# A change to a kernel

A Trainium2 kernel in raw Bass. Each change is traced through the code before it is run; then its result is given, and at the end why.

## The inputs

From the reference program:

~~~python
D_MODEL = 1024
BATCH = 1
SEQ = 128
DEPTH = 2
DEC_BATCH = 1
DEC_SEQ = 256
PAST_LEN = 128
GRID_W = 64
BLOCK_Q = 128
ROPE_BASE = 10000.0
EPS = 1e-6
N_BRANCH = 4
BRANCH_WIDTH = D_MODEL // 2
A_HEAD_DIM = 64
A_HEADS = BRANCH_WIDTH // A_HEAD_DIM
A_KV_HEADS = 2
B_GROUPS = 4
B_GROUP_DIM = BRANCH_WIDTH // B_GROUPS
B_CHUNK = 128
C_HEADS = 4
C_HEAD_DIM = BRANCH_WIDTH // C_HEADS
C_CHUNK = 128
D_HEADS = 4
D_VDIM = BRANCH_WIDTH // D_HEADS
D_HALF_DIM = D_VDIM // 2
PEER_HEADS = 8
PEER_NKEYS = 128
PEER_EXPERTS = PEER_NKEYS * PEER_NKEYS
PEER_QDIM = 256
PEER_TOPK = 16
PEER_BLOCK = 128
ALPHA = (2 * DEPTH) ** 0.25
BETA = (8 * DEPTH) ** -0.25
IN_WIDTH = sum(IN_SPLITS)
IN_SPLIT_POINTS = tuple(int(p) for p in np.cumsum(IN_SPLITS)[:-1])
kernel_name = 'hybrid_flow_backbone_step'
F32 = jnp.float32
~~~

The reference program's inputs, by name, type and shape:

~~~text
x_prompt: float32 [1, 128, 1024]
x_sample: float32 [1, 256, 1024]
cache_a_k: float32 [1, 2, 128, 2, 64]
cache_a_v: float32 [1, 2, 128, 2, 64]
cache_d_k: float32 [1, 2, 128, 4, 2, 64]
cache_d_v: float32 [1, 2, 128, 4, 128]
state_c_C: float32 [1, 2, 2, 4, 128, 128]
state_c_n: float32 [1, 2, 2, 4, 128]
state_c_m: float32 [1, 2, 2, 4]
c: float32 [1, 1024]
c_ctx: float32 [1024]
w_mod: float32 [2, 1024, 6144]
b_mod: float32 [2, 6144]
w_in: float32 [2, 1024, 9488]
attn_qk_gain: float32 [2, 2, 64]
gmlp_ws: float32 [2, 4, 128, 128]
gmlp_b: float32 [2, 4, 128]
mlstm_gate_bias: float32 [2, 2, 2, 4]
mlstm_gn: float32 [2, 4, 128]
diff_lambda: float32 [2, 4, 64]
diff_gn: float32 [2, 4, 128]
w_branch: float32 [2, 4, 512, 1024]
w_out: float32 [2, 1024, 1024]
ln_g: float32 [2, 2, 1024]
ln_b: float32 [2, 2, 1024]
peer_wq: float32 [2, 1024, 2048]
peer_keys: float32 [2, 8, 2, 128, 128]
peer_u: float32 [2, 16384, 1024]
peer_v: float32 [2, 16384, 1024]
~~~

## The kernel

This version passes the check below. Parts that the changes do not touch are left out, as marked.

~~~python
import math
from contextlib import ExitStack
import concourse.bass as bass
from concourse import mybir
DM = 1024
DEPTH = 2
P = 128
TILES = 3
T = TILES * P
KC = DM // P
BW = DM // 2
AH, AG, AD = 8, 2, 64
CH, CD = 4, 128
DH, DD, DV = 4, 64, 128
# ... lines 15 to 17 left out
PH, PKEYS, PTOP, PQ = 8, 128, 16, 128
EXPERTS = PKEYS * PKEYS
PICKS = PH * PTOP
# ... lines 21 to 44 left out
MERGE_ORDER = (0, 3, 1, 2)
MERGES = [(n, j) for n in MERGE_ORDER for j in range(KC)]
GAP = 2
C_FILL = [MERGES[GAP * g:GAP * (g + 1)] for g in range(2 * len(C_UNITS))]
LAST_MERGES = MERGES[GAP * 2 * len(C_UNITS):]
# ... lines 50 to 58 stand in the diff
    return out
def tensor_jobs():
    out = mod_jobs(0)
    for l in range(DEPTH):
        out += [("xT", l, t, hf) for t in range(TILES) for hf in range(2)]
# ... lines 64 to 66 left out
        for i in range(len(A_UNITS) + LAG_V):
# ... lines 68 to 71 left out
            if i >= LAG_V and (i - LAG_V) % AH == 0:
                out.append(("oA", l, (i - LAG_V) // AH))
# ... lines 74 to 107 left out
        out += [("out", l, hf, t) for hf in range(2) for t in range(TILES)]
        for t in range(TILES):
            out += [("x2T", l, t, 0), ("x2T", l, t, 1)]
        for t in range(TILES):
# ... lines 112 to 122 stand in the diff
    for j in jobs:
        if j[0] in HELD:
            b = HELD[j[0]][held % 2]
# ... lines 126 to 131 left out
    return out
N_PARAMS = 16
# ... lines 134 to 140 stand in the diff
            out += [(("wg", l, n, 0), ("gate", l, n, 3)), (("wb", l, n), ("br", l, n, 7)),
                    (("wg", l, n, 1), ("gate", l, n, 7))]
        out += [(("out", l, hf), ("out", l, hf, TILES - 1)) for hf in range(2)]
# ... lines 144 to 150 stand in the diff
          mlstm_gn, diff_lambda, diff_gn, w_branch, w_out, ln_g, ln_b, peer_wq, peer_keys, peer_u,
          peer_v, consts, y_prompt, y_sample, new_a_k, new_a_v, new_d_k, new_d_v, new_c_C, new_c_n,
          new_c_m):
    f32, u32 = mybir.dt.float32, mybir.dt.uint32
    ALU, ACT, X = mybir.AluOpType, mybir.ActivationFunctionType, mybir.AxisListType.X
    ctx = ExitStack()
    with ctx:
# ... lines 158 to 160 left out
        def sem(name):
            if name not in named:
                named[name] = ctx.enter_context(nc.semaphore(name))
            return named[name]
        x = sb("x", TILES * DM).rearrange("p (t d) -> p t d", t=TILES)
        hT = sb("hT", KC * T).rearrange("p (c t) -> p c t", c=KC)
        ring = sb("ring", RING * SLOT_W).rearrange("p (s n) -> p s n", s=RING)
        work = sb("work", 3076)
        cst = sb("cst", 1024 + 32)
        pars = sb("pars", 1180)
        states = sb("states", 2 * 2 * CH * (CD + 1))
# ... lines 172 to 197 left out
        merged = arena[:, d_at:d_at + KC * T].rearrange("p (c t) -> p c t", c=KC)
# ... lines 199 to 204 left out
        qTp = take(16 * T).rearrange("p (b t) -> p b t", b=16)
        keysT = take(16 * P).rearrange("p (b k) -> p b k", b=16)
        S = take(16 * PKEYS).rearrange("p (b k) -> p b k", b=16)
        cand = take(2048)
# ... lines 209 to 214 stand in the diff
        diag = work[:, 0:512].rearrange("p (h s) -> p h s", h=CH)
        kws = diag
        Mx = work[:, 512:1024].rearrange("p (h s) -> p h s", h=CH)
        Wc = work[:, 1024:1536].rearrange("p (h s) -> p h s", h=CH)
        WT = work[:, 1536:2048].rearrange("p (h s) -> p h s", h=CH)
        ND = work[:, 2048:2048 + CH * (CD + 1)].rearrange("p (h e) -> p h e", h=CH)
        tmp = work[:, 2564:2564 + 512]
        kd_flat = kTD.rearrange("p g k -> p (g k)")
        sg = kd_flat[:, 0:2 * T].rearrange("p (s k) -> p s k", s=2)
# ... lines 224 to 230 stand in the diff
        rope_cs = cst[:, 768:1024].rearrange("p (a t d) -> p a t d", a=2, t=2)
        iota16 = cst[:, 1024:1040]
# ... lines 233 to 242 left out
        c_state = states[:, 0:2 * SW].rearrange("p (a h e) -> p a h e", a=2, h=CH)
        c_new = states[:, 2 * SW:4 * SW].rearrange("p (a h e) -> p a h e", a=2, h=CH)
        modcol = small[:, 0:128].rearrange("p (l a c n) -> p l a c n", l=DEPTH, a=4, c=KC)
        silu_c = small[:, 128:144].rearrange("p (c n) -> p c n", c=KC)
        sig_c = small[:, 144:160].rearrange("p (c n) -> p c n", c=KC)
# ... lines 248 to 264 left out
        idx_slot = sb("idx_slot", 2 * SLOTS, u32).rearrange("p (a s) -> p a s", a=2)
# ... lines 266 to 269 left out
        tops = states[:, 0:256].rearrange("p (b k) -> p b k", b=16)
        ixs_u = states[:, 256:512].bitcast(u32).rearrange("p (b k) -> p b k", b=16)
        ixs_f = states[:, 512:768].rearrange("p (b k) -> p b k", b=16)
        best = states[:, 768:896].rearrange("p (h k) -> p h k", h=PH)
        pos = states[:, 896:1024].bitcast(u32).rearrange("p (h k) -> p h k", h=PH)
        pos_p = states[:, 1024:1152].bitcast(u32).rearrange("p (h k) -> p h k", h=PH)
# ... lines 276 to 284 stand in the diff
        turn = turns(jobs)
        filled = [sem(f"bank{i}_filled") for i in range(8)]
        emptied = [sem(f"bank{i}_emptied") for i in range(8)]
        loads = weight_loads()
        load_at = {key: i for i, (key, _) in enumerate(loads)}
        slot_loaded = [sem(f"weights{i}_loaded") for i in range(RING)]
        def wait_filled(eng, *job):
            b, k = turn[job]
            eng.wait_ge(filled[b], k + 1)
            return bank[b]
        def wait_emptied(eng, *job):
            b, k = turn[job]
            eng.wait_ge(emptied[b], k + 1)
        def empties(eng, ins, *job):
            b, k = turn[job]
            ins.then_inc(emptied[b], 1)
            eng.wait_ge(emptied[b], k + 1)
        def slot(eng, *key):
            i = load_at[key]
            if eng is not None:
                eng.wait_ge(slot_loaded[i % RING], 16 * (i // RING + 1))
            return ring[:, i % RING, :]
        def n_of(l, t):
            return l * TILES + t
        block = ctx.enter_context(nc.Block())
        @block.sync
        def _(sp):
# ... lines 312 to 314 left out
            def load(key):
                i = load_at[key]
                if i >= RING:
                    wait_filled(sp, *loads[i - RING][1])
                dst = ring[:, i % RING, :]
                kind, l = key[0], key[1]
# ... lines 321 to 330 stand in the diff
                    _, s, w = BLOCKS[key[2]]
                    sp.dma_start(dst[:, 0:KC * w].rearrange("p (c n) -> p c n", c=KC),
                                 w_in[l, :, s:s + w].rearrange("(c p) n -> p c n", p=P))\
                      .then_inc(slot_loaded[i % RING], 16)
                    return
                elif kind == "wg":
                    s = C_GATES + key[2] * DM + key[3] * 512
                    src = w_in[l, :, s:s + 512]
                elif kind == "wb":
                    sp.dma_start(dst.rearrange("p (c n) -> p c n", c=4),
                                 w_branch[l, key[2]].rearrange("(c p) n -> p c n", p=P))\
                      .then_inc(slot_loaded[i % RING], 16)
                    return
                elif kind == "out":
                    src = w_out[l, :, key[2] * 512:(key[2] + 1) * 512]
                elif kind == "q":
                    src = peer_wq[l, :, key[2] * 512:(key[2] + 1) * 512]
                else:
                    sp.dma_start(dst[:, 0:16 * PQ].rearrange("p (b d) -> p b d", b=16),
                                 peer_keys[l].rearrange("h a k d -> k (h a) d")).then_inc(slot_loaded[i % RING], 16)
                    return
                sp.dma_start(dst.rearrange("p (c n) -> p c n", c=KC), src.rearrange("(c p) n -> p c n", p=P))\
                  .then_inc(slot_loaded[i % RING], 16)
# ... lines 354 to 360 stand in the diff
                    load(("proj", l, b))
                if l:
                    sp.wait_ge(sem("x_final"), n_of(l - 1, TILES - 1) + 1)
                pl = sem("params_loaded")
                sp.dma_start(gains, attn_qk_gain[l].rearrange("a d -> (a d)").partition_broadcast(P)).then_inc(pl, 16)
                sp.dma_start(cg_bias, mlstm_gate_bias[l].rearrange("a b h -> (a b h)").partition_broadcast(P)).then_inc(pl, 16)
                sp.dma_start(lam_v, diff_lambda[l].rearrange("a d -> (a d)").partition_broadcast(P)
                             .rearrange("p (a b d) -> p a b d", a=2, b=2)).then_inc(pl, 16)
                sp.dma_start(gn, mlstm_gn[l].rearrange("h d -> (h d)").partition_broadcast(P)).then_inc(pl, 16)
                sp.dma_start(dgn, diff_gn[l].rearrange("h d -> (h d)").partition_broadcast(P)).then_inc(pl, 16)
# ... lines 371 to 375 left out
                sp.dma_start(m_lat.rearrange("p a h -> p (a h)"),
                             state_c_m[0, l].rearrange("a h -> (a h)").partition_broadcast(P)).then_inc(pl, 16)
# ... lines 378 to 383 left out
                for b in range(RING, len(BLOCKS)):
                    load(("proj", l, b))
                for n in MERGE_ORDER:
                    load(("wg", l, n, 0))
# ... lines 388 to 394 stand in the diff
                sp.dma_start(gl1[:, 2, :], ln_g[l, 0].partition_broadcast(P)).then_inc(g1, 16)
                sp.dma_start(gl1[:, 3, :], ln_b[l, 0].partition_broadcast(P)).then_inc(g1, 16)
                for hf in range(2):
                    load(("out", l, hf))
# ... lines 399 to 415 stand in the diff
                sp.wait_ge(sem("x_final"), n_of(DEPTH - 1, t) + 1)
                sp.dma_start(y_sample[0, (t - 1) * P:t * P, :], x[:, t, :]).then_inc(sem("y_stored"), 16)
            sp.wait_ge(sem("y_stored"), 48)
        @block.tensor
        def _(pe):
            at = [0]
            def begin(*job):
                assert jobs[at[0]] == job, (jobs[at[0]], job)
                at[0] += 1
                b, k = turn[job]
                if k:
                    pe.wait_ge(emptied[b], k)
                return bank[b]
            def done(ins, *job):
                ins.then_inc(filled[turn[job][0]], 1)
            def transposes(job, srcs):
                out = begin(*job)
# ... lines 433 to 444 stand in the diff
                        wait_emptied(pe, "mod", l, j)
                        for i in range(4):
                            last = pe.matmul(out[:, 2 * i:2 * i + 2], m_stage[:, j % 2, i * P:(i + 1) * P],
                                             ident[0:2, 0:2], start=True, stop=True)
                        done(last, "mcol", l, j)
            pe.wait_ge(sem("consts_loaded"), 16)
            pe.wait_ge(sem("silu_ready"), 1)
            modulation(0)
            for l in range(DEPTH):
                if l == 0:
                    pe.wait_ge(sem("x_loaded"), 32)
                for t in range(TILES):
                    if l:
                        pe.wait_ge(sem("x_final"), n_of(l - 1, t) + 1)
                    for hf in range(2):
                        transposes(("xT", l, t, hf), [x[:, t, (4 * hf + i) * P:(4 * hf + i + 1) * P] for i in range(4)])
# ... lines 461 to 494 left out
                for t in range(TILES):
                    pe.wait_ge(sem("qa_ready"), n_of(l, t) + 1)
# ... lines 497 to 505 left out
                for i in range(n_a + LAG_V):
                    if i < n_a:
                        t, h = A_UNITS[i]
                        k0, nk = KEY_SLOTS[t][0] * P, len(KEY_SLOTS[t]) * P
                        half = slice(64 * (h % 2), 64 * (h % 2) + 64)
# ... lines 511 to 532 left out
                for t in range(TILES):
                    pe.wait_ge(sem("qd_ready"), n_of(l, t) + 1)
# ... lines 535 to 542 left out
                for i in range(n_d + LAG_V):
                    if i < n_d:
                        t, h = D_UNITS[i]
                        k0, nk = KEY_SLOTS[t][0] * P, len(KEY_SLOTS[t]) * P
                        for j in range(2):
                            half = slice(64 * j, 64 * j + 64)
# ... lines 549 to 572 left out
                for t in range(TILES):
                    pe.wait_ge(sem("vn_ready"), n_of(l, t) + 1)
# ... lines 575 to 657 left out
                for t in range(TILES):
                    pe.wait_ge(sem("x_mid"), n_of(l, t) + 1)
                    for hf in range(2):
                        transposes(("x2T", l, t, hf), [x[:, t, (4 * hf + i) * P:(4 * hf + i + 1) * P] for i in range(4)])
                for t in range(TILES):
                    for hf in range(2):
                        wait_emptied(pe, "x2T", l, t, hf)
                        transposes(("h2", l, t, hf), [hT[:, 4 * hf + i, t * P:(t + 1) * P] for i in range(4)])
                for j in range(2 * PH):
                    wq = slot(pe, "q", l, j // 4).rearrange("p (c n) -> p c n", c=KC)
                    out = begin("q", l, j)
                    for k in range(KC):
                        last = pe.matmul(out[:, 0:T], wq[:, k, (j % 4) * P:(j % 4 + 1) * P], hT[:, k, :],
                                         start=k == 0, stop=k == KC - 1)
# ... lines 672 to 677 left out
                for j in range(2 * PH):
                    wait_emptied(pe, "q", l, j)
                for t in range(TILES):
                    for i in range(4):
                        out = begin("sc", l, t, i)
                        for k in range(4):
# ... lines 684 to 691 stand in the diff
            steps = [0]
            def step(ins):
                ins.then_inc(sem("act_steps"), 1)
                steps[0] += 1
                act.wait_ge(sem("act_steps"), steps[0])
            def copy_out(job, dst, width=512, scale=None):
                src = wait_filled(act, *job)[:, 0:width]
                if len(dst.shape) == 3:
                    src = src.rearrange("p (a b) -> p a b", a=dst.shape[1])
                if scale is None:
# ... lines 702 to 709 stand in the diff
                    job = ("proj", l, b, t)
                    if name == "cg":
                        copy_out(job, cg[:, t, :], 16)
                    elif name == "ck":
                        copy_out(job, ck[:, t, :], 512, CD ** -0.5)
                    elif name == "cv":
                        copy_out(job, cv[:, t, :, 0:CD])
                    elif name == "co":
                        src = wait_filled(act, *job)
                        empties(act, act.activation(co[:, t, :], src, ACT.Sigmoid), *job)
                    else:
                        copy_out(job, {"aq": aq, "akv": akv, "dq": dq, "dk": dk, "dv": dv, "bu": bu,
                                       "bv": bv, "cq": cq}[name][:, t, :], w)
                def merge(n, j):
# ... lines 724 to 727 left out
                    empties(act, act.activation(sg[:, j % 2, :], src[:, 0:T], ACT.Sigmoid), "gate", l, n, j)
# ... lines 729 to 731 left out
                copy_out(("wsT", l), wsT)
                for t in range(TILES):
# ... lines 734 to 739 stand in the diff
                    nk = len(KEY_SLOTS[t]) * P
                    if i >= 6:
# ... lines 742 to 744 left out
                    step(act.activation(pr[:, i % 6, 0:nk], src[:, 0:nk], ACT.Exp, bias=negm[:, i:i + 1],
                                        scale=AD ** -0.5, accum_out=sums[:, i:i + 1]))
                    act.sem_inc(emptied[turn["sA", l, i][0]], 1)
# ... lines 748 to 752 left out
                for t in range(TILES):
                    copy_out(("qTD", l, t), qTD[:, :, t * P:(t + 1) * P])
                for s in range(4):
                    copy_out(("kTD", l, s), kTD[:, :, s * P:(s + 1) * P])
# ... lines 757 to 760 left out
                for i in range(n_d + LAG_T):
                    if i < n_d:
# ... lines 763 to 768 left out
                        for j in range(2):
                            act.wait_ge(sem("d_negmax"), 2 * (l * n_d + i) + j + 1)
                            src = wait_filled(act, "sD", l, i, j)
                            step(act.activation(pr[:, (2 * i + j) % 6, 0:nk], src[:, 0:nk], ACT.Exp,
                                                bias=negm[:, 2 * i + j:2 * i + j + 1], scale=DD ** -0.5,
                                                accum_out=sums[:, 2 * i + j:2 * i + j + 1]))
                            act.sem_inc(emptied[turn["sD", l, i, j][0]], 1)
# ... lines 776 to 802 left out
                for u, (t, a) in enumerate(C_UNITS):
# ... lines 804 to 818 left out
                    for p2 in range(2):
                        src = wait_filled(act, "num", l, u, p2).rearrange("p (h e) -> p h e", h=2)[:, :, 0:CD + 1]
                        empties(act, act.copy(ND[:, 2 * p2:2 * p2 + 2, :], src), "num", l, u, p2)
                    for n, j in C_FILL[2 * u + 1]:
                        merge(n, j)
                for t in range(TILES):
                    copy_out(("yT", l, 2, t), yT[2][:, :, t * P:(t + 1) * P])
# ... lines 826 to 828 left out
                for t in range(TILES):
                    for hf in range(2):
                        copy_out(("h2", l, t, hf), h2[:, t, hf * 512:(hf + 1) * 512])
                for j in range(2 * PH):
                    copy_out(("q", l, j), qTp[:, j, :], T)
                for i in range(4):
# ... lines 835 to 847 stand in the diff
        @block.vector
        def _(v):
            steps = [0]
            def step(ins):
                ins.then_inc(sem("vec_steps"), 1)
                steps[0] += 1
                v.wait_ge(sem("vec_steps"), steps[0])
# ... lines 855 to 859 left out
            def bc(ap, shape, axis):
                return ap.unsqueeze(axis).to_broadcast(shape)
            def rope(src, n, t):
# ... lines 863 to 870 left out
                step(v.tensor_tensor(s3, s3, bc(rope_cs[:, 0, t, :], [P, n, 64], 1), ALU.mult))
                step(v.tensor_tensor(src, src, tmp[:, 0:n * 64], ALU.add))
            def rms_heads(src, n, d):
                s3 = src.rearrange("p (n d) -> p n d", n=n)
                step(v.tensor_tensor(tmp[:, 0:n * d], src, src, ALU.mult))
                step(v.tensor_reduce(ms[:, 0:n], tmp[:, 0:n * d].rearrange("p (n d) -> p n d", n=n), X, ALU.add))
                step(v.tensor_scalar(ms[:, 0:n], ms[:, 0:n], 1.0 / d, EPS, ALU.mult, ALU.add))
                inv_sqrt(n)
                step(v.tensor_tensor(s3, s3, bc(rs[:, 0:n], [P, n, d], 2), ALU.mult))
            def modulate(job, l, t, hf, which):
                src = wait_filled(v, *job)
                cond = 0 if t == 0 else 1
                for i in range(4):
                    k = 4 * hf + i
                    last = v.tensor_scalar(hT[:, k, t * P:(t + 1) * P], src[:, i * P:(i + 1) * P],
# ... lines 886 to 909 stand in the diff
                step(last)
                step(v.bn_aggr(aggr[:, 0, :], stats[:, 0:2, :].rearrange("p a s -> p (a s)")))
                step(v.tensor_scalar(ms[:, 0:1], aggr[:, 0, 1:2], EPS, None, ALU.add))
                inv_sqrt(1)
                step(v.tensor_scalar(xt, xt, aggr[:, 0, 0:1], rs[:, 0:1], ALU.subtract, ALU.mult))
                step(v.tensor_tensor(xt, xt, lg, ALU.mult))
                step(v.tensor_tensor(xt, xt, lb, ALU.add))
            v.memset(small[:, 468:472], 0.0)
# ... lines 918 to 924 stand in the diff
                    for hf in range(2):
                        modulate(("xT", l, t, hf), l, t, hf, 0)
# ... lines 927 to 930 left out
                step(v.tensor_reduce(lam_e, tmp[:, 0:128].rearrange("p (a d) -> p a d", a=2), X, ALU.add))
                v.sem_inc(sem("lam_sums"), 1)
                for t in range(TILES):
# ... lines 934 to 936 left out
                    step(v.tensor_tensor(q3, q3, bc(gains[:, 0, :], [P, AH, AD], 1), ALU.mult))
# ... lines 938 to 1018 left out
                        empties(v, v.tensor_copy(yD[:, t, :], bank[turn["oD", l, t][0]]), "oD", l, t)
# ... lines 1020 to 1066 left out
                def merge(n, j):
                    wait_emptied(v, "gate", l, n, j)
                    src = wait_filled(v, "br", l, n, j)[:, 0:T]
                    dst = merged[:, j, :] if n == MERGE_ORDER[0] else prod
# ... lines 1071 to 1080 left out
                for u, (t, a) in enumerate(C_UNITS):
# ... lines 1082 to 1097 left out
                    if u in C_UPDATES:
                        dst = m_lat[:, a, :] if t else m_out[:, a, :]
# ... lines 1100 to 1173 left out
                for hf in range(2):
                    cols = slice(hf * 512, (hf + 1) * 512)
                    for t in range(TILES):
                        src = wait_filled(v, "out", l, hf, t)
                        empties(v, v.tensor_tensor(z, src, gl1[:, 0 if t == 0 else 1, cols], ALU.mult),
                                "out", l, hf, t)
                        step(v.scalar_tensor_tensor(out=x[:, t, cols], in0=x[:, t, cols], scalar=ALPHA, in1=z,
                                                    op0=ALU.mult, op1=ALU.add))
                        v.sem_inc(sem("x_mixed"), 1)
                for t in range(TILES):
                    layer_norm(x[:, t, :], gl1[:, 2, :], gl1[:, 3, :])
                    v.sem_inc(sem("x_mid"), 1)
                for t in range(TILES):
# ... lines 1187 to 1193 stand in the diff
                    r3 = rep.rearrange("p (b k) -> p b k", b=16)
                    for b in range(16):
                        last = v.max(tops[:, b, 0:8], S[:, b, :])
                    step(last)
                    for b in range(16):
                        v.max_index(ixs_u[:, b, 0:8], tops[:, b, 0:8], S[:, b, :])
                        last = v.match_replace(r3[:, b, :], tops[:, b, 0:8], S[:, b, :], -3.0e38)
                    step(last)
                    v.sem_inc(sem("scores_used"), 1)
# ... lines 1203 to 1225 left out
                    for h in range(PH):
                        last = v.max_index(pos[:, h, 8:16], best[:, h, 8:16], q3[:, h, :])
                    step(last)
                    r4 = rep.rearrange("p (h a b) -> p h a b", h=PH, a=PTOP)
                    x4 = ixs_f.rearrange("p (h a) k -> p h a k", a=2)
                    for a, dst in ((0, e_a), (1, e_b)):
# ... lines 1232 to 1236 left out
                        step(v.tensor_tensor(r4, bc(pos_f, [P, PH, PTOP, PTOP], 3),
                                             iota16.unsqueeze(1).unsqueeze(1).to_broadcast([P, PH, PTOP, PTOP]),
                                             ALU.is_equal))
# ... lines 1240 to 1246 stand in the diff
                    v.sem_inc(sem("gate_args"), 1)
                    v.wait_ge(sem("gate_exps"), n + 1)
# ... lines 1249 to 1254 stand in the diff
                    with v.Fori(0, ROUNDS // 2) as k:
                        for half in range(2):
                            c8 = k * 2 + half
                            for j in range(SLOTS):
                                v.wait_ge(sem(f"row{j}_loaded"), (c8 + (2 * n * ROUNDS + 1)) * 16)
                                v.tensor_tensor_reduce(out=rows[:, j, :], in0=rows[:, j, :], in1=h2[:, t, :],
                                                       scale=1.0, scalar=0.0, op0=ALU.mult, op1=ALU.add,
                                                       accum_out=dots[:, half, j:j + 1])\
                                 .then_inc(sem("rows_free"), 1)
                            v.wait_ge(sem("rows_free"), c8 * SLOTS + (used0 + 2 * SLOTS))
                            v.tensor_copy(act_a[:, bass.ds(c8 * SLOTS, SLOTS)], dots[:, half, :])\
# ... lines 1266 to 1275 stand in the diff
                             .then_inc(sem("coefs_ready"), 1)
                            v.wait_ge(sem("coefs_ready"), c8 + (n * ROUNDS + 1))
                            for j in range(SLOTS):
                                v.wait_ge(sem(f"row{j}_loaded"), (c8 + (2 * n * ROUNDS + ROUNDS + 1)) * 16)
                                v.scalar_tensor_tensor(out=acc, in0=rows[:, j, :], scalar=coefs[:, half, j:j + 1],
                                                       in1=acc, op0=ALU.mult, op1=ALU.add)\
                                 .then_inc(sem("rows_free"), 1)
                                v.wait_ge(sem("rows_free"), c8 * SLOTS + (used0 + PICKS + SLOTS + j + 1))
                    v.wait_ge(sem("gl2_loaded"), 16 * (4 * l + (3 if t == 0 else 4)))
                    step(v.tensor_tensor(acc, acc, gl2[:, 0, :], ALU.mult))
                    step(v.scalar_tensor_tensor(out=x[:, t, :], in0=x[:, t, :], scalar=ALPHA, in1=acc,
# ... lines 1287 to 1294 stand in the diff
            def powers(count):
                for _ in range(count):
# ... lines 1297 to 1314 stand in the diff
                wait_emptied(g, "proj", l, BLK["akv"], 0)
                kv = sem("kv_stored")
# ... lines 1317 to 1322 left out
                powers(2 * TILES)
# ... lines 1324 to 1328 left out
                with nc.allow_non_contiguous_dma("one column of the states"):
                    for a in range(2):
                        g.dma_start(new_c_n[0, l, a].rearrange("h d -> d h"), c_new[:, a, :, CD]).then_inc(st, 16)
                g.dma_start(new_c_m[0, l].rearrange("a h -> (a h)").unsqueeze(0),
                            m_out[0:1].rearrange("p a h -> p (a h)")).then_inc(st, 16)
                powers(TILES)
                powers(TILES)
                for t in range(TILES):
                    n = n_of(l, t)
                    g.wait_ge(sem("idx_ready"), n + 1)
# ... lines 1339 to 1362 stand in the diff
        "state_c_m", "c", "c_ctx", "w_mod", "b_mod", "w_in", "attn_qk_gain", "gmlp_ws", "gmlp_b",
        "mlstm_gate_bias", "mlstm_gn", "diff_lambda", "diff_gn", "w_branch", "w_out", "ln_g", "ln_b",
        "peer_wq", "peer_keys", "peer_u", "peer_v"]
_OUTS = [(1, P, DM), (1, 2 * P, DM), (1, DEPTH, P, AG, AD), (1, DEPTH, P, AG, AD), (1, DEPTH, P, DH, 2, DD),
         (1, DEPTH, P, DH, DV), (1, DEPTH, 2, CH, CD, CD), (1, DEPTH, 2, CH, CD), (1, DEPTH, 2, CH)]
# ... lines 1368 to 1406 left out
~~~

## The check

Each version is built for the chip and then run in the instruction-level simulator with its race detector on. The run must end, and the outputs must be finite and agree with the reference within bounds. A version can fail by a data race, a semaphore race, a deadlock, NaN or inf, wrong values, a read of memory that it has not written, or a refusal by the build. The simulator fills memory that was never written with NaN and refuses most reads of bytes that still belong to an earlier tile.

## Change 1, to the kernel above

~~~diff
--- before.py
+++ after.py
@@ -50,9 +50,13 @@
 assert [n for n, _ in LAST_MERGES] == [2] * KC
 SLOTS = 8
 ROUNDS = PICKS // SLOTS
-def mod_jobs(l):
+MODS = 12
+EARLY_MODS = 4
+PE_ROUNDS = 4
+PE_PICKS = PE_ROUNDS * SLOTS
+def mod_jobs(l, first=0, last=MODS):
     out = []
-    for j in range(12):
+    for j in range(first, last):
         out.append(("mod", l, j))
         if j // 2 in (0, 1, 3, 4):
             out.append(("mcol", l, j))
@@ -112,11 +116,16 @@
             out += [("h2", l, t, 0), ("h2", l, t, 1)]
         out += [("q", l, j) for j in range(2 * PH)]
         out += [("kT", l, i) for i in range(4)]
-        out += [("sc", l, t, i) for t in range(TILES) for i in range(4)]
+        out += [("sc", l, 0, i) for i in range(4)]
         if l + 1 < DEPTH:
-            out += mod_jobs(l + 1)
+            out += mod_jobs(l + 1, 0, EARLY_MODS)
+        out += [("sc", l, 1, i) for i in range(4)]
+        if l + 1 < DEPTH:
+            out += mod_jobs(l + 1, EARLY_MODS)
+        out += [("sc", l, 2, i) for i in range(4)]
+        out += [("vsum", l, t, hf) for t in range(TILES - 1) for hf in range(2)]
     return out
-HELD = {"oA": (6, 7), "oD": (6, 7)}
+HELD = {"oA": (6, 7), "oD": (6, 7), "vsum": (6, 7)}
 BANKS = 6
 def turns(jobs):
     used, out, i, held = [0] * 8, {}, 0, 0
@@ -134,7 +143,7 @@
 RING = 3
 SLOT_W = KC * 512
 def weight_loads():
-    out = [(("mod", 0, j), ("mod", 0, j)) for j in range(12)]
+    out = [(("mod", 0, j), ("mod", 0, j)) for j in range(MODS)]
     for l in range(DEPTH):
         out += [(("proj", l, b), ("proj", l, b, TILES - 1)) for b in range(len(BLOCKS))]
         for n in MERGE_ORDER:
@@ -144,7 +153,7 @@
         out += [(("q", l, c), ("q", l, 4 * c + 3)) for c in range(4)]
         out += [(("keys", l), ("kT", l, 3))]
         if l + 1 < DEPTH:
-            out += [(("mod", l + 1, j), ("mod", l + 1, j)) for j in range(12)]
+            out += [(("mod", l + 1, j), ("mod", l + 1, j)) for j in range(MODS)]
     return out
 def build(nc, x_prompt, x_sample, cache_a_k, cache_a_v, cache_d_k, cache_d_v, state_c_C, state_c_n,
           state_c_m, c, c_ctx, w_mod, b_mod, w_in, attn_qk_gain, gmlp_ws, gmlp_b, mlstm_gate_bias,
@@ -209,6 +218,7 @@
         rep = take(2048)
         rows = take(SLOTS * DM).rearrange("p (s d) -> p s d", s=SLOTS)
         acc = take(DM)
+        spread_w = qTp.rearrange("p b t -> p (b t)")[:, 0:PE_PICKS * P].rearrange("p (k q) -> p k q", k=PE_PICKS)
         gl2 = hT.rearrange("p c t -> p (c t)").rearrange("p (a d) -> p a d", a=3)
         pr = work[:, 0:6 * 384].rearrange("p (s k) -> p s k", s=6)
         pt = work[:, 6 * 384:8 * 384].rearrange("p (s k) -> p s k", s=2)
@@ -224,7 +234,7 @@
         prod = kd_flat[:, 2 * T:3 * T]
         z = work[:, 0:512]
         m_stage = work[0:2, 0:1024].rearrange("p (s n) -> p s n", s=2)
-        b_stage = work[0:2, 1024:2048].rearrange("p (s n) -> p s n", s=2)
+        b_stage = work[0:1, 1024:2048].rearrange("p (s n) -> p s n", s=2)
         ident, ones = cst[:, 0:128], cst[:, 128:256]
         tri = cst[:, 256:512].rearrange("p (a t) -> p a t", a=2)
         negmask = cst[:, 512:768].rearrange("p (a t) -> p a t", a=2)
@@ -276,9 +286,9 @@
         pos_f = states[:, 1152:1280].rearrange("p (h k) -> p h k", h=PH)
         e_a = states[:, 1280:1408].rearrange("p (h k) -> p h k", h=PH)
         e_b = states[:, 1408:1536].rearrange("p (h k) -> p h k", h=PH)
-        idx = states[:, 1536:1664].bitcast(u32)
-        act_a = states[:, 1664:1792]
-        coef = states[:, 1792:1920]
+        idx = states[:, 1536:1792].bitcast(u32).rearrange("p (a k) -> p a k", a=2)
+        act_a = states[:, 1792:1920]
+        coef = states[:, 1920:2048]
         bank = [ctx.enter_context(nc.psum_tensor(f"bank{i}", [P, 512], f32))[:, :] for i in range(8)]
         mod_dram = nc.dram_tensor("mod_rows", (DEPTH, 2, 6 * DM), f32, kind="Internal").ap()
         jobs = tensor_jobs()
@@ -321,10 +331,10 @@
                 if kind == "mod":
                     j = key[2]
                     if j >= 2 or l:
-                        wait_emptied(sp, "mod", *((l, j - 2) if j >= 2 else (l - 1, 10 + j)))
+                        wait_filled(sp, "mod", *((l, j - 2) if j >= 2 else (l - 1, MODS - 2 + j)))
                     if l and j == 0:
                         sp.wait_ge(sem("x_mixed"), 2 * TILES * l)
-                    sp.dma_start(b_stage[:, j % 2, :], b_mod[l, j * 512:(j + 1) * 512].partition_broadcast(2))\
+                    sp.dma_start(b_stage[:, j % 2, :], b_mod[l, j * 512:(j + 1) * 512].unsqueeze(0))\
                       .then_inc(sem(f"b_mod{j % 2}_loaded"), 16)
                     src = w_mod[l, :, j * 512:(j + 1) * 512]
                 elif kind == "proj":
@@ -354,7 +364,7 @@
             with nc.allow_non_contiguous_dma("columns of small vectors"):
                 sp.dma_start(cond_raw[:, :, 0], c_ctx.rearrange("(c p) -> p c", p=P)).then_inc(sem("cond_loaded"), 16)
                 sp.dma_start(cond_raw[:, :, 1], c[0].rearrange("(c p) -> p c", p=P)).then_inc(sem("cond_loaded"), 16)
-            for j in range(12):
+            for j in range(MODS):
                 load(("mod", 0, j))
             for l in range(DEPTH):
                 for b in range(RING):
@@ -388,7 +398,8 @@
                     load(("wb", l, n))
                     load(("wg", l, n, 1))
                 wait_filled(sp, "yT", l, 2, TILES - 1)
-                sp.wait_ge(sem("mod_stored"), 16 * 12 * (l + 1))
+                for i in range(2):
+                    sp.wait_ge(sem(f"mod_stored{i}"), 16 * MODS // 2 * (l + 1))
                 g1 = sem("gl1_loaded")
                 for n in range(2):
                     sp.dma_start(gl1[:, n, :], mod_dram[l, n, 2 * DM:3 * DM].partition_broadcast(P)).then_inc(g1, 16)
@@ -399,17 +410,20 @@
                 for k in range(4):
                     load(("q", l, k))
                 load(("keys", l))
+                if l + 1 < DEPTH:
+                    for j in range(RING):
+                        load(("mod", l + 1, j))
                 wait_filled(sp, "q", l, 2 * PH - 1)
                 wait_filled(sp, "h2", l, TILES - 1, 1)
                 g2 = sem("gl2_loaded")
                 sp.dma_start(gl2[:, 0, :], mod_dram[l, 0, 5 * DM:6 * DM].partition_broadcast(P)).then_inc(g2, 16)
                 sp.dma_start(gl2[:, 1, :], ln_g[l, 1].partition_broadcast(P)).then_inc(g2, 16)
                 sp.dma_start(gl2[:, 2, :], ln_b[l, 1].partition_broadcast(P)).then_inc(g2, 16)
+                if l + 1 < DEPTH:
+                    for j in range(RING, MODS):
+                        load(("mod", l + 1, j))
                 sp.wait_ge(sem("x_final"), n_of(l, 0) + 1)
                 sp.dma_start(gl2[:, 0, :], mod_dram[l, 1, 5 * DM:6 * DM].partition_broadcast(P)).then_inc(g2, 16)
-                if l + 1 < DEPTH:
-                    for j in range(12):
-                        load(("mod", l + 1, j))
             sp.wait_ge(sem("x_final"), n_of(DEPTH - 1, 0) + 1)
             sp.dma_start(y_prompt[0], x[:, 0, :]).then_inc(sem("y_stored"), 16)
             for t in (1, 2):
@@ -433,12 +447,14 @@
                 for i, s in enumerate(srcs):
                     last = pe.transpose(out[:, i * P:(i + 1) * P], s, ident)
                 done(last, *job)
-            def modulation(l):
-                for j in range(12):
+            def modulation(l, first=0, last_j=MODS):
+                for j in range(first, last_j):
                     out = begin("mod", l, j)
+                    pe.wait_ge(sem(f"b_mod{j % 2}_loaded"), 16 * (MODS // 2 * l + j // 2 + 1))
+                    pe.matmul(out[0:2, :], ones[0:1, 0:2], b_stage[:, j % 2, :], start=True, stop=False)
                     w = slot(pe, "mod", l, j).rearrange("p (c n) -> p c n", c=KC)
                     for k in range(KC):
-                        last = pe.matmul(out[0:2, :], silu_c[:, k, :], w[:, k, :], start=k == 0, stop=k == KC - 1)
+                        last = pe.matmul(out[0:2, :], silu_c[:, k, :], w[:, k, :], start=False, stop=k == KC - 1)
                     done(last, "mod", l, j)
                     if j // 2 in (0, 1, 3, 4):
                         out = begin("mcol", l, j)
@@ -684,8 +700,22 @@
                             last = pe.matmul(out[:, k * P:(k + 1) * P], qTp[:, 4 * i + k, t * P:(t + 1) * P],
                                              keysT[:, 4 * i + k, :], start=True, stop=True)
                         done(last, "sc", l, t, i)
-                if l + 1 < DEPTH:
-                    modulation(l + 1)
+                    if l + 1 < DEPTH and t < 2:
+                        modulation(l + 1, *((0, EARLY_MODS) if t == 0 else (EARLY_MODS, MODS)))
+                for t in range(TILES - 1):
+                    n = n_of(l, t)
+                    out = [begin("vsum", l, t, hf) for hf in range(2)]
+                    pe.wait_ge(sem("weights_spread"), l * (TILES - 1) + t + 1)
+                    for c8 in range(PE_ROUNDS):
+                        for j in range(SLOTS):
+                            i = c8 * SLOTS + j
+                            pe.wait_ge(sem(f"row{j}_loaded"), (2 * n * ROUNDS + ROUNDS + c8 + 1) * 16)
+                            for hf in range(2):
+                                last = pe.matmul(out[hf], spread_w[:, i, :], rows[:, j, hf * 512:(hf + 1) * 512],
+                                                 start=i == 0, stop=i == PE_PICKS - 1)
+                            last.then_inc(sem("rows_free"), 1)
+                    pe.wait_ge(sem("rows_free"), (2 * n + 1) * PICKS + SLOTS + PE_PICKS)
+                    pe.sem_inc(sem("v_summed"), 1)
             assert at[0] == len(jobs)
         @block.scalar
         def _(act):
@@ -702,8 +732,31 @@
                     empties(act, act.copy(dst, src), *job)
                 else:
                     empties(act, act.mul(dst, src, scale), *job)
+            def modulation(l, first=0, last_j=MODS):
+                if l and first == 0:
+                    act.wait_ge(sem("x_mixed"), 2 * TILES * l)
+                for j in range(first, last_j):
+                    src = wait_filled(act, "mod", l, j)
+                    if j >= 2 or l:
+                        act.wait_ge(sem(f"mod_stored{j % 2}"), 16 * (MODS // 2 * l + j // 2))
+                        jj, ll = (j - 2, l) if j >= 2 else (MODS - 2 + j, l - 1)
+                        if jj // 2 in (0, 1, 3, 4):
+                            wait_filled(act, "mcol", ll, jj)
+                    empties(act, act.copy(m_stage[:, j % 2, :], src[0:2, :]), "mod", l, j)
+                    act.dma_start(mod_dram[l, :, j * 512:(j + 1) * 512], m_stage[:, j % 2, :])\
+                       .then_inc(sem(f"mod_stored{j % 2}"), 16)
+                    if j // 2 in (0, 1, 3, 4):
+                        src = wait_filled(act, "mcol", l, j)
+                        a = {0: 0, 1: 1, 3: 2, 4: 3}[j // 2]
+                        dst = modcol[:, l, a, 4 * (j % 2):4 * (j % 2) + 4, :].rearrange("p c n -> p (c n)")
+                        if a % 2:
+                            last = act.activation(dst, src[:, 0:8], ACT.Identity, bias=1.0)
+                        else:
+                            last = act.copy(dst, src[:, 0:8])
+                        empties(act, last, "mcol", l, j)
             act.wait_ge(sem("cond_loaded"), 32)
             act.activation(silu_c, cond_raw, ACT.Sigmoid).then_inc(sem("cond_sigmoid"), 1)
+            modulation(0)
             for l in range(DEPTH):
                 def project(b, t):
                     name, _, w = BLOCKS[b]
@@ -734,6 +787,8 @@
                     copy_out(("qTA", l, t), qTA[:, :, t * P:(t + 1) * P])
                 for s in range(4):
                     copy_out(("kTA", l, s), kTA[:, :, s * P:(s + 1) * P], 256)
+                for i in range(2):
+                    act.wait_ge(sem(f"mod_stored{i}"), 16 * MODS // 2 * (l + 1))
                 n_a = len(A_UNITS)
                 for i in range(n_a):
                     t, h = A_UNITS[i]
@@ -835,13 +890,20 @@
                     copy_out(("kT", l, i), keysT[:, 4 * i:4 * i + 4, :])
                 for t in range(TILES):
                     n = n_of(l, t)
-                    if t:
-                        act.wait_ge(sem("scores_used"), n)
-                    for i in range(4):
-                        copy_out(("sc", l, t, i), S[:, 4 * i:4 * i + 4, :])
+                    if t == 0:
+                        for i in range(4):
+                            copy_out(("sc", l, t, i), S[:, 4 * i:4 * i + 4, :])
+                        if l + 1 < DEPTH:
+                            modulation(l + 1, 0, EARLY_MODS)
+                    if t + 1 < TILES:
+                        act.wait_ge(sem("scores_used"), n + 1)
+                        for i in range(4):
+                            copy_out(("sc", l, t + 1, i), S[:, 4 * i:4 * i + 4, :])
                     act.wait_ge(sem("gate_args"), n + 1)
                     step(act.activation(best, best, ACT.Exp))
                     act.sem_inc(sem("gate_exps"), 1)
+                    if l + 1 < DEPTH and t == 0:
+                        modulation(l + 1, EARLY_MODS)
                     act.wait_ge(sem("dots_ready"), n + 1)
                     step(act.activation(act_a, act_a, ACT.Gelu))
                     act.sem_inc(sem("gelu_ready"), 1)
@@ -886,24 +948,6 @@
                                            modcol[:, l, which + 1, k, cond:cond + 1],
                                            modcol[:, l, which, k, cond:cond + 1], ALU.mult, ALU.add)
                 empties(v, last, *job)
-            def modulation(l):
-                for j in range(12):
-                    src = wait_filled(v, "mod", l, j)
-                    v.wait_ge(sem(f"b_mod{j % 2}_loaded"), 16 * (6 * l + j // 2 + 1))
-                    if j >= 2 or l:
-                        v.wait_ge(sem(f"mod_stored{j % 2}"), 16 * (6 * l + j // 2))
-                        jj, ll = (j - 2, l) if j >= 2 else (10 + j, l - 1)
-                        if jj // 2 in (0, 1, 3, 4):
-                            wait_filled(v, "mcol", ll, jj)
-                    empties(v, v.tensor_tensor(m_stage[:, j % 2, :], src[0:2, :], b_stage[:, j % 2, :], ALU.add),
-                            "mod", l, j)
-                    v.sem_inc(sem("mod_row"), 1)
-                    if j // 2 in (0, 1, 3, 4):
-                        src = wait_filled(v, "mcol", l, j)
-                        a = {0: 0, 1: 1, 3: 2, 4: 3}[j // 2]
-                        dst = modcol[:, l, a, 4 * (j % 2):4 * (j % 2) + 4, :].rearrange("p c n -> p (c n)")
-                        add = 1.0 if a % 2 else 0.0
-                        empties(v, v.tensor_scalar(dst, src[:, 0:8], add, None, ALU.add), "mcol", l, j)
             def layer_norm(xt, lg, lb):
                 for i in range(2):
                     last = v.bn_stats(stats[:, i, :], xt[:, i * 512:(i + 1) * 512])
@@ -918,7 +962,7 @@
             v.wait_ge(sem("cond_sigmoid"), 1)
             v.tensor_tensor(silu_c, silu_c, cond_raw, ALU.mult).then_inc(sem("silu_ready"), 1)
             v.wait_ge(sem("consts_loaded"), 16)
-            modulation(0)
+            v.wait_ge(sem("ms_set"), 1)
             for l in range(DEPTH):
                 lam_init = 0.8 - 0.6 * math.exp(-0.3 * l)
                 for t in range(TILES):
@@ -1187,7 +1231,7 @@
                     for hf in range(2):
                         modulate(("x2T", l, t, hf), l, t, hf, 2)
                 v.wait_ge(sem("state_stored"), 16 * 5 * (l + 1))
-                for t in range(TILES):
+                def pick_experts(t):
                     n = n_of(l, t)
                     for i in range(4):
                         wait_emptied(v, "sc", l, t, i)
@@ -1240,7 +1284,7 @@
                         step(v.tensor_tensor(r4, r4, bc(x4[:, :, a, :], [P, PH, PTOP, PTOP], 2), ALU.mult))
                         step(v.tensor_reduce(dst, r4, X, ALU.add))
                     step(v.tensor_scalar(e_a, e_a, float(PKEYS), float(l * EXPERTS), ALU.mult, ALU.add))
-                    step(v.tensor_tensor(idx.rearrange("p (h k) -> p h k", h=PH), e_a, e_b, ALU.add))
+                    step(v.tensor_tensor(idx[:, n % 2, :].rearrange("p (h k) -> p h k", h=PH), e_a, e_b, ALU.add))
                     v.sem_inc(sem("idx_ready"), 1)
                     step(v.tensor_copy(gmax, best[:, :, 0]))
                     step(v.tensor_tensor(best, best, bc(gmax, [P, PH, PTOP], 2), ALU.subtract))
@@ -1249,6 +1293,9 @@
                     step(v.tensor_reduce(gmax, best, X, ALU.add))
                     step(v.reciprocal(gmax, gmax))
                     step(v.tensor_tensor(best, best, bc(gmax, [P, PH, PTOP], 2), ALU.mult))
+                pick_experts(0)
+                for t in range(TILES):
+                    n = n_of(l, t)
                     used0 = 2 * PICKS * n
                     if n == 0:
                         v.sem_inc(sem("rows_free"), SLOTS)
@@ -1266,10 +1313,21 @@
                              .then_inc(sem("dots_kept"), 1)
                             v.wait_ge(sem("dots_kept"), c8 + (n * ROUNDS + 1))
                     v.sem_inc(sem("dots_ready"), 1)
-                    step(v.memset(acc, 0.0))
                     v.wait_ge(sem("gelu_ready"), n + 1)
                     step(v.tensor_tensor(coef, act_a, best.rearrange("p h k -> p (h k)"), ALU.mult))
-                    with v.Fori(0, ROUNDS // 2) as k:
+                    if t + 1 < TILES:
+                        wait_filled(v, "sc", l, TILES - 1, 3)
+                        step(v.tensor_tensor(spread_w, bc(ident, [P, PE_PICKS, P], 1),
+                                             bc(coef[:, 0:PE_PICKS], [P, PE_PICKS, P], 2), ALU.mult))
+                        v.sem_inc(sem("weights_spread"), 1)
+                        pick_experts(t + 1)
+                        v.wait_ge(sem("v_summed"), l * (TILES - 1) + t + 1)
+                        for hf in range(2):
+                            empties(v, v.tensor_copy(acc[:, hf * 512:(hf + 1) * 512],
+                                                     bank[turn["vsum", l, t, hf][0]]), "vsum", l, t, hf)
+                    else:
+                        step(v.memset(acc, 0.0))
+                    with v.Fori(PE_ROUNDS // 2 if t + 1 < TILES else 0, ROUNDS // 2) as k:
                         for half in range(2):
                             c8 = k * 2 + half
                             v.tensor_copy(coefs[:, half, :], coef[:, bass.ds(c8 * SLOTS, SLOTS)])\
@@ -1287,8 +1345,6 @@
                                                 op0=ALU.mult, op1=ALU.add))
                     layer_norm(x[:, t, :], gl2[:, 1, :], gl2[:, 2, :])
                     v.sem_inc(sem("x_final"), 1)
-                    if l + 1 < DEPTH and t == 1:
-                        modulation(l + 1)
         @block.gpsimd
         def _(g):
             done = [0]
@@ -1297,18 +1353,9 @@
                     done[0] += 1
                     g.wait_ge(sem("squares_ready"), done[0])
                     g.tensor_tensor(rs, ms, nhalf, ALU.pow).then_inc(sem("roots_ready"), 1)
-            def store_rows(l):
-                for j in range(12):
-                    g.wait_ge(sem("mod_row"), 12 * l + j + 1)
-                    g.dma_start(mod_dram[l, :, j * 512:(j + 1) * 512], m_stage[:, j % 2, :])\
-                     .then_inc(sem(f"mod_stored{j % 2}"), 16)
-                g.wait_ge(sem("mod_stored0"), 16 * 6 * (l + 1))
-                g.wait_ge(sem("mod_stored1"), 16 * 6 * (l + 1))
-                g.sem_inc(sem("mod_stored"), 16 * 12)
             g.memset(ms, 1.0).then_inc(sem("ms_set"), 1)
             g.wait_ge(sem("ms_set"), 1)
             g.wait_ge(sem("consts_loaded"), 16)
-            store_rows(0)
             for l in range(DEPTH):
                 powers(2 * TILES)
                 g.wait_ge(sem("ak_ready"), l + 1)
@@ -1339,24 +1386,27 @@
                     for phase, table in enumerate((peer_u, peer_v)):
                         flat = table.rearrange("l e d -> (l e) d")
                         base = (2 * n + phase) * ROUNDS
-                        with g.Fori(0, ROUNDS // 2) as k:
-                            for half in range(2):
-                                c8 = k * 2 + half
-                                g.wait_ge(sem("rows_free"), c8 * SLOTS + (base * SLOTS + 1))
+                        def gather(r, half):
+                            g.wait_ge(sem("rows_free"), r * SLOTS + (base * SLOTS + 1))
+                            g.sem_inc(sem("slots_claimed"), 1)
+                            g.tensor_copy(idx_slot[:, half, :], idx[:, n % 2, bass.ds(r * SLOTS, SLOTS)])\
+                             .then_inc(sem("indices_ready"), 1)
+                            g.wait_ge(sem("indices_ready"), r + (base + 1))
+                            g.sem_inc(sem("slots_claimed"), 1)
+                            for j in range(SLOTS):
+                                g.wait_ge(sem("rows_free"), r * SLOTS + (base * SLOTS + j + 1))
                                 g.sem_inc(sem("slots_claimed"), 1)
-                                g.tensor_copy(idx_slot[:, half, :], idx[:, bass.ds(c8 * SLOTS, SLOTS)])\
-                                 .then_inc(sem("indices_ready"), 1)
-                                g.wait_ge(sem("indices_ready"), c8 + (base + 1))
-                                g.sem_inc(sem("slots_claimed"), 1)
-                                for j in range(SLOTS):
-                                    g.wait_ge(sem("rows_free"), c8 * SLOTS + (base * SLOTS + j + 1))
-                                    g.sem_inc(sem("slots_claimed"), 1)
-                                    g.indirect_dma_start(rows[:, j, :], None, flat,
-                                                         bass.IndirectOffsetOnAxis(ap=idx_slot[:, half, j:j + 1], axis=0))\
-                                     .then_inc(sem(f"row{j}_loaded"), 16)
-                    powers(1)
-                    if l + 1 < DEPTH and t == 1:
-                        store_rows(l + 1)
+                                g.indirect_dma_start(rows[:, j, :], None, flat,
+                                                     bass.IndirectOffsetOnAxis(ap=idx_slot[:, half, j:j + 1], axis=0))\
+                                 .then_inc(sem(f"row{j}_loaded"), 16)
+                        gather(0, 0)
+                        if t and phase == 0:
+                            powers(1)
+                        with g.Fori(0, ROUNDS // 2 - 1) as k:
+                            gather(k * 2 + 1, 1)
+                            gather(k * 2 + 2, 0)
+                        gather(ROUNDS - 1, 1)
+                powers(1)
             g.wait_ge(sem("kv_stored"), 64 * DEPTH)
             g.wait_ge(sem("state_stored"), 16 * 5 * DEPTH)
 _INS = ["x_prompt", "x_sample", "cache_a_k", "cache_a_v", "cache_d_k", "cache_d_v", "state_c_C", "state_c_n",
~~~

### Trace

1. The hunks, in order.
- Job lists: `MODS`, `EARLY_MODS = 4`, `PE_ROUNDS = 4`, `PE_PICKS = 32`. Mod jobs of l+1 go between the score tiles. `vsum` is held on banks 6 and 7.
- `spread_w` aliases `qTp`. `b_stage` shrinks to one partition. `idx` doubles; `act_a` and `coef` move.
- SP: mod loads wait on `filled`, the bias is one row, and mods of l+1 load earlier. `mod_stored0/1` replace `mod_stored`.
- PE: bias by a K=1 matmul, and new `vsum` matmuls that increment `rows_free` and `v_summed`.
- ACT: takes `modulation` and its stores, and prefetches S for t+1.
- DVE: loses `modulation`, gains a `ms_set` wait, `pick_experts(t)`, the `weights_spread` write, and a `Fori` that starts at `PE_ROUNDS // 2`.
- GpSimd: loses `store_rows`; gathers go through `gather(r, half)`; `powers(1)` moves.

2. Job order. PE runs sc 0, mods 0..3, sc 1, mods 4..11, sc 2, then `vsum` t=0 and t=1. The list gives the same order, so `assert jobs[at[0]] == job` holds. With l=1 there are no mods. Over six banks sc 2's four jobs then reuse the banks of sc 0 (2, 3) and sc 1 (0, 1), which ACT empties after `scores_used`. No cycle here.

3. `spread_w` is 32*128 = 4096 columns, and `qTp` has 16*384 = 6144. Does the DVE write overtake a score matmul that reads `qTp`? `wait_filled(v, "sc", l, TILES - 1, 3)` precedes the write. The Trainium skill states that matmuls complete in program order, so all score reads are over. Closed. PE reads it after `weights_spread`.

4. `states` holds 2*2*4*129 = 2064 columns and `coef` ends at 2048. `pick_experts(t+1)` overwrites columns up to 1536 plus `idx[:, n % 2]`; `coef` was already formed from `best`, so it survives. The alternate `idx` half keeps tile t's picks for the gathers of phase 1.

5. Bias matmul: `ones[0:1, 0:2]` against `b_stage[:, j % 2, :]` gives [2, 512] with `start=True`, and the eight weight matmuls follow with `start=False`. PE waits `b_mod{j%2}_loaded` at 16*(6l + j//2 + 1). The reload for j+2 waits for mod j filled, which comes after that read. Shapes and order close.

6. ACT modulation. Is `modcol`, now written by ACT, ordered with DVE's `modulate`? For l=0, twenty jobs precede `xT`. Job 20 reuses the bank of job 14, which is mod 8. ACT empties mod 8 after mcol 0..3, since `empties` waits for each completion. So PE's begin of `xT` comes after those columns, and DVE waits for `xT`. Columns 2 and 3 are needed only at `x2T`, much later. For l=1 every mod is finished before `gelu_ready` of layer 0's first tile. Closed.
`m_stage` reuse waits for `mod_stored{j % 2}` and for the earlier `mcol`. The `z` bytes in `work` are guarded by `x_mixed`, and the later `pr` writes by the two `mod_stored` waits.

7. Could ACT and DVE block each other at t=0? ACT copies sc 0, runs mods 0..3, waits `scores_used`, copies sc 1, waits `gate_args`, exponentiates, runs mods 4..11, then waits `dots_ready`. DVE picks, computes the dots of all sixteen rounds, signals `dots_ready`, and gets `gelu_ready`. SP's remaining mod loads precede its wait on `x_final`. No cycle. DVE then waits for sc 2, which PE reaches after the mods. That also closes.
In `pick_experts(1)` S is already refilled, and ACT reaches the second `gate_args` after gelu 0.

8. `vsum` at n=0. PE waits `row{j}_loaded` at (0 + 16 + c8 + 1)*16, for c8 = 0..3: 272, 288, 304, 320. GpSimd's phase 1 has base 16, so its round c8 brings slot j's count to (17 + c8)*16. They agree.
`rows_free` starts at 8 and DVE's dots add 128, giving 136. PE adds 32, giving 168. PE's wait is 128 + 8 + 32 = 168. It passes, and `v_summed` becomes 1, which meets DVE's wait. The two PE accumulation groups sit in different banks, and `start` is set only at i == 0. DVE copies both into `acc`.

9. The gather split: gather(0,0), then pairs (1,1),(2,0) up to (13,1),(14,0), then (15,1): sixteen rounds, with `indices_ready` at base + r + 1 each. Round r waits for slot 0 of round r-1 to be freed, so all DMAs of round r-2, which used the same `idx_slot` half, have been consumed. The moved `powers(1)` for tile t comes after gather(0,0) of t+1. That gather needs the picks of t+1 and rows freed in tile t's last round, both of which DVE gives before its `layer_norm`. No cycle by itself.

10. DVE's shortened loop at t=0, l=0, so n=0: `v.Fori(PE_ROUNDS // 2 if t + 1 < TILES else 0, ROUNDS // 2)` runs k = 2..7, hence c8 = 4..15, twelve rounds. Do the counters inside tolerate a start at 4?
- `row{j}_loaded`: (4 + 0 + 16 + 1)*16 = 336, which is round 4 of phase 1. It agrees.
- `rows_free`: 4*8 + 0 + 128 + 8 + 0 + 1 = 169, right after PE's 168. It agrees.
- `coefs_ready`: the copy does `.then_inc(sem("coefs_ready"), 1)`, followed by `v.wait_ge(sem("coefs_ready"), c8 + (n * ROUNDS + 1))`. First trip: the wait value is 4 + 0 + 1 = 5, and the semaphore has received one increment, value 1.

11. Does anything else supply the missing four? In the earlier loop, k from 0 made c8 + 1 equal the number of copies, and sixteen rounds a tile made n * ROUNDS the base. The diff adds no increment of `coefs_ready`: PE's rounds increment `rows_free` and `v_summed` only, and DVE adds `weights_spread`. The wait line is unchanged. The next increment is on the copy of half = 1, behind this wait on the same engine. So DVE stands at 1 against 5 for ever.

12. Consequences. GpSimd has round 4 loaded and round 5 needs `rows_free` above 168, which DVE would give. SP waits on `x_final`; ACT waits for tile 1's `dots_ready`. Nothing else can free DVE, so the run stops before layer 0's first tile is normalised.

13. Weighing. Memory ordering, banks and sums closed in steps 2 to 9, with no earlier certain fault. The unmatched `coefs_ready` count is met on every schedule at the first trip of the first shortened loop. The forecast is a hang of the vector engine on its own semaphore.

Verdict before the run: it deadlocks (chance of passing: 3 in 100).

### Result

The version deadlocked.

~~~text
DeadlockException: Deadlock detected!
simulate(): machine quiescent with 6 timeline(s) still parked — deadlock:
  Core 0: DVE waits for an instruction of its own.
  The program has branches, so an instruction said to be still to come may never run.
  Core 0: DVE is stuck at I-15788 (FusedRegOps, just before kernel.py:1338): coefs_ready (Sem188) is 1 and must be >= 5. DVE I-9214 (TensorCopy, kernel.py:1333) adds 1 on each pass of its loop, and DVE is stuck in that loop at I-15788; 11 more instructions would add to it.
  Core 0: SP is stuck at I-240 (DMACopy, kernel.py:426): x_final (Sem130) is 0 and must be >= 1. DVE I-9350 (EventSemaphore, just after kernel.py:960) would add 1, but comes 63 instructions after I-15788, where DVE is stuck; 5 more instructions would add to it.
  Core 0: PE is stuck at I-2896 (EventSemaphore, just before kernel.py:714): weights_spread (Sem149) is 1 and must be >= 2. DVE I-9439 (EventSemaphore, just before kernel.py:1240) would add 1, but comes 114 instructions after I-15788, where DVE is stuck; 2 more instructions would add to it.
  Core 0: ACT is stuck at I-6361 (Activation, kernel.py:908): dots_ready (Sem177) is 1 and must be >= 2. DVE I-9432 (EventSemaphore, just before kernel.py:1317) would add 1, but comes 110 instructions after I-15788, where DVE is stuck; 4 more instructions would add to it.
  ... the rest is left out
~~~

## Trying a fix

Steps 10 and 11 found this fault: `coefs_ready` is 1 and must be >= 5 in DVE's shortened loop. A repair must credit the `PE_ROUNDS` skipped copies in both shortened tiles; crediting before the loop keeps every wait and the `n * ROUNDS` base unchanged.

~~~diff
--- before.py
+++ after.py
@@ -1321,4 +1321,5 @@
                                              bc(coef[:, 0:PE_PICKS], [P, PE_PICKS, P], 2), ALU.mult))
                         v.sem_inc(sem("weights_spread"), 1)
+                        v.sem_inc(sem("coefs_ready"), PE_ROUNDS)
                         pick_experts(t + 1)
                         v.wait_ge(sem("v_summed"), l * (TILES - 1) + t + 1)
~~~

The credit of 4 makes the first copy reach 5, and each shortened tile adds 4 + 12 = 16, so tile 2 and layer 1 start at their expected bases. The credit follows all earlier waits on the same engine. `dots_kept` and `rows_free` still cover sixteen rounds. The remaining risk is a fault hidden behind the stop, likeliest in the reuse of banks 6 and 7 by layer 1, whose waits are partly left out, or a race in the new sharing of rows. Chance of passing: 77 in 100.

The patched version passed the check.

The run confirms that the credit ends the stop and that the version passes; the patched version was not run on a chip. This cures the fault and gives up no overlap or part of the change. "A repair must credit" is false as a must: lowering the wait value by the copies skipped so far would serve too. The worry over banks 6 and 7 was a guess at left-out lines, and no fault showed there.

## Why change 1 failed

The rule comes from the code: a wait for at least a count passes only if increments that add up to that count can arrive without passing the wait itself. This wait is meant to cover every copy made so far, but its value counts the skipped rounds as well. In the kernel before the change, the loop from 0 over sixteen rounds a tile made the value exact.

A chip would hang too (not run): the Trainium skill's page on hangs lists unsatisfiable semaphore waits as a cause.

The trace in hindsight. The forecast of a deadlock was right, and steps 10 and 11 decided it. Step 12's "before layer 0's first tile is normalised" is false as worded: the `layer_norm` before `x_mid` had already run, and only the one before `x_final`, still 0, was outstanding. Its account of ACT waiting on tile 1's `dots_ready` agrees with the message.

Step 2's "which ACT empties after `scores_used`" holds for sc 1 only: ACT copies sc 0 out before that layer's first wait on `scores_used`. Steps 2 and 6 rest on a six-bank rotation whose lines in `turns` are partly left out. Step 11 names the sixteen-round base but does not work out tile 1, where the old wait would be 21 against 13 copies. The patched version, which adds one line ahead of this loop, supports the closures of steps 2 to 9 in the simulator only.

To carry over. When a change moves some rounds of a loop to another engine and starts the loop later, recount every semaphore wait computed from the loop index against the increments really made, including the rounds skipped in earlier tiles.
